# A change to a kernel

A Trainium2 kernel in Tile. Each change is traced through the code before it is run; then its result is given, and at the end why.

## The inputs

From the reference program:

~~~python
D_MODEL = 1024
BATCH = 1
SEQ = 512
DEPTH = 2
DEC_BATCH = 8
DEC_SEQ = 8
PAST_LEN = 4096
PAGE_SIZE = 128
N_MIXERS = 4
ALPHA = (2 * DEPTH) ** 0.25
BETA = (8 * DEPTH) ** -0.25
LN_EPS = 1e-5
RMS_EPS = 1e-5
S5_WIDTH = D_MODEL
S5_GROUP = 16
S5_GROUPS = S5_WIDTH // S5_GROUP
S5_STATE = 64
POOL_WIDTH = D_MODEL
POOL_WINDOWS = (2, 4, 8, 16)
POOL_GROUP = POOL_WIDTH // len(POOL_WINDOWS)
POOL_BUF = max(POOL_WINDOWS) - 1
CMLP_WIDTH = D_MODEL
CMLP_CHUNK = 128
CMLP_HEADS = 4
CMLP_HEAD_DIM = CMLP_WIDTH // CMLP_HEADS
SSD_INNER = 2 * D_MODEL
SSD_HEAD_DIM = 64
SSD_HEADS = SSD_INNER // SSD_HEAD_DIM
SSD_STATE = 128
SSD_GROUPS = 4
SSD_CONV = 4
SSD_CHUNK = 128
SSD_CONV_DIM = SSD_INNER + 2 * SSD_GROUPS * SSD_STATE
SSD_PROJ = SSD_INNER + SSD_CONV_DIM + SSD_HEADS
PEER_HEADS = 8
PEER_NKEYS = 128
PEER_EXPERTS = PEER_NKEYS * PEER_NKEYS
PEER_TOPK = 16
PEER_QDIM = 256
PEER_HALF = PEER_QDIM // 2
PEER_BLOCK = 128
kernel_name = 'hybrid_s5_pool_gmlp_ssd_peer_step'
~~~

The reference program's inputs, by name, type and shape:

~~~text
x_prompt: float32 [1, 512, 1024]
x_sample: float32 [8, 8, 1024]
state_s5_re: float32 [8, 64, 64]
state_s5_im: float32 [8, 64, 64]
state_pool: float32 [8, 15, 1024]
state_ssd_conv: float32 [8, 3, 3072]
state_ssd: float32 [8, 32, 64, 128]
s5_w_in: float32 [1024, 1024]
s5_a_re: float32 [64, 64]
s5_a_im: float32 [64, 64]
s5_log_dt: float32 [64]
s5_b_re: float32 [64, 64, 16]
s5_b_im: float32 [64, 64, 16]
s5_c_re: float32 [64, 16, 64]
s5_c_im: float32 [64, 16, 64]
s5_d: float32 [1024]
s5_w_glu: float32 [1024, 1024]
s5_b_glu: float32 [1024]
s5_w_out: float32 [1024, 1024]
pool_w_in: float32 [1024, 1024]
pool_w_grp: float32 [4, 256, 256]
pool_scale: float32 [1024]
pool_w_out: float32 [1024, 1024]
cmlp_w_in: float32 [1024, 2048]
cmlp_b_in: float32 [2048]
cmlp_ln_g: float32 [1024]
cmlp_ln_b: float32 [1024]
cmlp_w_s: float32 [4, 128, 128]
cmlp_b_s: float32 [4, 128]
cmlp_w_out: float32 [1024, 1024]
ssd_w_in: float32 [1024, 5152]
ssd_conv_w: float32 [4, 3072]
ssd_conv_b: float32 [3072]
ssd_dt_bias: float32 [32]
ssd_a_log: float32 [32]
ssd_d: float32 [32]
ssd_norm_g: float32 [2048]
ssd_w_out: float32 [2048, 1024]
ln1_g: float32 [2, 1024]
ln1_b: float32 [2, 1024]
ln2_g: float32 [2, 1024]
ln2_b: float32 [2, 1024]
peer_w_q: float32 [2, 1024, 2048]
peer_keys: float32 [2, 8, 2, 128, 128]
peer_u: float32 [2, 16384, 1024]
peer_v: float32 [2, 16384, 1024]
~~~

## The kernel

This version passes the check below. Parts that the changes do not touch are left out, as marked.

~~~python
from contextlib import ExitStack
import numpy as np
import concourse.bass as bass
import concourse.tile as tile
from concourse import mybir
F32 = mybir.dt.float32
F32R = mybir.dt.float32r
F16 = mybir.dt.float16
I32 = mybir.dt.int32
U32 = mybir.dt.uint32
AF = mybir.ActivationFunctionType
OP = mybir.AluOpType
X = mybir.AxisListType.X
PSUM = bass.MemoryType.PSUM
DRAM = bass.MemoryType.DRAM
D = 1024
KD = 8
SEQ = 512
NB = 8
TS = 64
NT = SEQ + TS
NC = 72
ND = 384
NX = 640
ALPHA = float(4.0 ** 0.25)
EPS = 1e-5
MAGIC = 12582912.0
GS = 16384.0
STEP = -1.0
NG = 12
CR0, CR, GC, PRE = -10.0, (4.5, 6.8), (2.0, 2.0), 1
NPO = 36
XB, WS, WG = 5, (3, 2), 3
PA, HB = 6, 3
SW = 0.55
BT, GB, HC, PW = 1, 32, 2.0, (1,)
GE, S3, S4 = 0.98, 90, 4
VL = (43, 44, 45)
ORDER = [a for a in range(128) if (a + 1) * NPO // 128 > a * NPO // 128]
ORDER += [a for a in range(128) if a not in ORDER]
OFF = [0, 16, 24, 29, 33, 36, 38, 40] + list(range(42, 50))
class Weights:
    def __init__(self, k, pool, srcs):
        self.k, self.pool, self.srcs = k, pool, srcs
        self.raw, self.hl = {}, {}
        self.nl = self.nh = self.ns = self.nu = 0
    def load(self, n):
        while self.nl < min(n, len(self.srcs)):
            src, nk = self.srcs[self.nl][:2]
            t = self.pool.tile([128, KD, 128], F32, name="wr", bufs=3)
            self.k.nc.sync.dma_start(t[:, :nk], src)
            self.raw[self.nl] = t[:, :nk]
            self.nl += 1
    def high(self, n):
        while self.nh < min(n, len(self.srcs)):
            self.load(self.nh + 1)
            nk = self.srcs[self.nh][1]
            h = self.pool.tile([128, KD, 128], F32R, name="wh", bufs=2)
            self.k.nc.scalar.activation(h[:, :nk], self.raw[self.nh], AF.Copy)
            self.hl[self.nh] = [h]
            self.nh += 1
    def split(self, n):
        self.high(n)
        while self.ns < min(n, len(self.srcs)):
            nk = self.srcs[self.ns][1]
            h, l = self.hl[self.ns][0], self.pool.tile([128, KD, 128], F32R, name="wl", bufs=2)
            e = self.k.nc.gpsimd if self.srcs[self.ns][2:] else self.k.nc.vector
            e.tensor_tensor(l[:, :nk], self.raw.pop(self.ns), h[:, :nk].bitcast(F32), op=OP.subtract)
            self.hl[self.ns].append(l)
            self.ns += 1
    def next(self, ahead=1):
        self.split(self.nu + 1)
        self.load(self.nu + 3)
        w = self.hl.pop(self.nu)
        self.nu += 1
        return w
    def next_raw(self):
        if self.nh > self.nu:
            return None
        self.load(self.nu + 3)
        w = self.raw.pop(self.nu)
        self.nu += 1
        self.nh = self.ns = self.nu
        return w
    def ahead(self, low=True):
        self.high(self.nu + 1)
        if low:
            self.split(self.nu + 1)
        self.load(self.nu + 3)
class Columns:
    def __init__(self, main):
        self.main, self.tail = main, None
    def __getitem__(self, i):
        p, k, cols = i
        a, b = cols.start or 0, cols.stop
        return self.main[p, k, a:b] if b <= ND else self.tail[p, k, a - ND:b - ND]
class K:
    def __init__(self, tc, I, O, dbg=None):
        self.tc, self.nc, self.I, self.O, self.dbg = tc, tc.nc, I, O, dbg or {}
        self.st, self.pre = {}, []
    def mm(self, out, lhsT, rhs, start, stop):
        self.nc.tensor.matmul(out, lhsT, rhs, start=start, stop=stop)
    def split(self, h, l, src):
        self.nc.scalar.activation(h, src, AF.Copy)
        self.nc.vector.tensor_tensor(l, src, h.bitcast(F32), op=OP.subtract)
    def pool(self, st, name, **kw):
        kw = dict(bufs=1, side="right", reuse_waits="tile") | kw
        return st.enter_context(self.tc.tile_pool(name=name, **kw))
    def ps(self):
        return self.psa.tile([128, 512], F32, name="pa")
    def psB(self):
        return self.psb.tile([128, 512], F32, name="pb")
    def run(self):
        with ExitStack() as ctx:
            self.ctx = ctx
            tc, nc, I = self.tc, self.nc, self.I
            ctx.enter_context(tc.manual_schedule())
            P = lambda name, bufs=1, **kw: ctx.enter_context(tc.tile_pool(name=name, bufs=bufs, **kw))
            self.const = P("const")
            wp = P("wp")
            self.psa = P("psa", 6, space=PSUM)
            self.psb = P("psb", 2, space=PSUM)
            self.dram = P("dram", 1, space=DRAM)
            srcs = [(I["w_in"][m], KD) for m in range(KD)] + [(I["w_glu"][m], KD) for m in range(KD)]
            for layer in range(2):
                if layer:
                    srcs += [(I["pw_in"][m], KD) + ("pool",) * (m in PW) for m in range(KD)] + [(I["w_grp"][m], 2) for m in range(KD)]
                srcs += [(I["w_q"][layer, c], KD, "pool") for c in range(16)] + [(I["U"][layer, a], KD) + ("pool",) * (a == ORDER[0]) for a in ORDER]
            self.W = Weights(self, wp, srcs)
            self.consts()
            self.pt = self.passthrough()
            for layer in range(2):
                self.s5() if layer == 0 else self.pool_mixer()
                self.peer(layer)
    def consts(self):
        nc, c = self.nc, self.const
        V, G = nc.vector, nc.gpsimd
        it = c.tile([128, 128], I32, name="it")
        G.iota(it, pattern=[[1, 128]], base=0, channel_multiplier=-1)
        self.ident = c.tile([128, 128], F32, name="ident")
        V.tensor_scalar(self.ident, it, 0.0, None, op0=OP.is_equal)
        self.diag = c.tile([128, 16], F32, name="diag")
        V.tensor_scalar(it[:, :16], it[:, :16], 15, None, op0=OP.bitwise_and)
        V.tensor_scalar(self.diag, it[:, :16], 0.0, None, op0=OP.is_equal)
    def route_consts(self, c):
        nc = self.nc
        V, G = nc.vector, nc.gpsimd
        it2 = c.tile([128, 16], I32, name="it2")
        G.iota(it2, pattern=[[1, 16]], base=0, channel_multiplier=0)
        self.off = c.tile([128, 2, 16], F16, name="off")
        for r in range(16):
            G.memset(self.off[:, 0, r:r + 1], float(OFF[r]))
            G.memset(self.off[:, 1, r:r + 1], float(OFF[r] - (OFF[r - 1] if r else 0)))
        self.iota16 = c.tile([128, 16], F16, name="iota16")
        V.tensor_copy(self.iota16, it2)
    def passthrough(self):
        nc, I, O = self.nc, self.I, self.O
        Q = nc.sync
        z = self.zp.tile([128, 512], F32, name="zero")
# ... lines 160 to 168 left out
        yield
        for b in range(NB):
            Q.dma_start(O["ssd_s"][b].rearrange("h p n -> (h p) n"), I["state_ssd"][b].rearrange("h p n -> (h p) n"))
            yield
    def proj(self, outs, w, xh, xl, nk=KD, k0=0, ks=None):
        h, l = w
        for k in ks or range(nk):
            for i, (a, b) in enumerate(((h, xh), (h, xl), (l, xh))):
                for o, sl in outs:
                    self.mm(o, a[:, k, :], b[:, k0 + k, sl], k == 0 and i == 0, k == nk - 1 and i == 2)
    def exp_(self, out, x, p, tag):
        V = self.nc.vector
        n = x.shape[1]
        m, r, q = (p.tile([128, n], F32, name=f"{tag}{i}") for i in range(3))
        ti = p.tile([128, n], I32, name=f"{tag}i")
# ... lines 184 to 194 left out
    def sincos(self, sn, cs, ang, p):
        V = self.nc.vector
        n = ang.shape[1]
        m, r, z, s, c = (p.tile([128, n], F32, name=f"sc{i}") for i in range(5))
# ... lines 199 to 214 left out
        yield V.scalar_tensor_tensor(c, c, -0.5, z, op0=OP.add, op1=OP.mult)
        V.scalar_tensor_tensor(cs, s, -2.0, s, op0=OP.mult, op1=OP.mult)
        yield V.tensor_scalar(c, c, 1.0, None, op0=OP.add)
        V.tensor_scalar(cs, cs, 1.0, None, op0=OP.add)
        yield V.scalar_tensor_tensor(sn, s, 2.0, c, op0=OP.mult, op1=OP.mult)
    def s5(self):
        tc, nc, I, O = self.tc, self.nc, self.I, self.O
        V, G, A, S = nc.vector, nc.gpsimd, nc.scalar, nc.sync
        R0, R1, R2, R3, R4, LB, L0, L1 = (ExitStack() for _ in range(8))
        p0 = self.pool(R0, "s5a")
        p1 = self.pool(R1, "s5b")
        p2 = self.pool(R2, "s5c")
        small = lambda n: p2.tile([128, 64], F32, name=n)
        ldt, lr, li = small("ldt"), small("lr"), small("li")
        A.dma_start(ldt, I["ldt"]); A.dma_start(lr, I["lam_r"]); A.dma_start(li, I["lam_i"])
        b1, b2, c1, c2 = (p2.tile([128, 64, 16], F32, name=k) for k in ("b1", "b2", "c1", "c2"))
        xH = p2.tile([128, KD, NT], F32R, name="x0H"); xL = p2.tile([128, KD, NT], F32R, name="x0L")
        xraw = {}
        def xload(k):
            xraw[k] = p2.tile([128, NT], F32, name="xraw", bufs=XB)
            S.dma_start(xraw[k], I["xT0"][:, k, :])
# ... lines 236 to 239 left out
        PW = p0.tile([128, 9, 2, 64], F32, name="PW")
        CL = p1.tile([128, 64, 9, 16], F32, name="CL")
        BT = LB.enter_context(tc.tile_pool(name="s5t", bufs=1, reuse_waits="tile")).tile([128, 64, 128], F32, name="BT")
        bb = p1.tile([128, 64, 16], F32, name="bb")
        U8 = p1.tile([128, 64, NC], F32, name="U8")
        tg = p2.tile([128, 4, 9, 16], F32, name="tg")
        bc = lambda a: a[:, :, None].to_broadcast([128, a.shape[1], 16])
        def cmul(E, outr, outi, ar, ai, b_r, b_i, t):
            E.tensor_tensor(outr, ar, b_r, op=OP.mult)
            E.tensor_tensor(t, ai, b_i, op=OP.mult)
            E.tensor_tensor(outr, outr, t, op=OP.subtract)
            E.tensor_tensor(outi, ar, b_i, op=OP.mult)
            E.tensor_tensor(t, ai, b_r, op=OP.mult)
            E.tensor_tensor(outi, outi, t, op=OP.add)
        def powered(E, jobs, a, b, last):
            def args(e, w):
                n, k = e.stop - e.start, len(range(9)[w])
                sh = [128, n, k, 16]
                pw = [PW[:, w, r, e].rearrange("p s e -> p e s")[:, :, :, None].to_broadcast(sh) for r in range(2)]
                return pw, [t[:, e, None, :].to_broadcast(sh) for t in (a, b)]
            todo = [(o, t) + args(e, w) for o, t, e, w in jobs]
# ... lines 261 to 266 left out
        def params():
            dt, mag, ang, sn, cs, lad = (small(k) for k in ("dt", "mag", "ang", "sn", "cs", "lad"))
            den, t1, t2 = (small(k) for k in ("den", "t1", "t2"))
            V.tensor_tensor(den, lr, lr, op=OP.mult)
# ... lines 271 to 280 left out
            ex = self.exp_(mag, lad, p2, "e")
            for i, _ in enumerate(self.sincos(sn, cs, ang, p2)):
                next(ex, None)
                if i % 3 == 2:
                    yield
            for _ in ex:
                pass
            V.memset(PW[:, 0, 0, :], 1.0)
            V.memset(PW[:, 0, 1, :], 0.0)
            V.tensor_tensor(PW[:, 1, 0, :], mag, cs, op=OP.mult)
            V.tensor_tensor(PW[:, 1, 1, :], mag, sn, op=OP.mult)
            yield
            tmp = p2.tile([128, 4, 8, 16], F32, name="BL", bufs=4).rearrange("p a b c -> p a (b c)")[:, :, :64]
            for b in (1, 2, 4):
                sh = [128, b, 64]
                cmul(V, PW[:, b + 1:2 * b + 1, 0, :], PW[:, b + 1:2 * b + 1, 1, :],
                     PW[:, b:b + 1, 0, :].to_broadcast(sh), PW[:, b:b + 1, 1, :].to_broadcast(sh),
                     PW[:, 1:b + 1, 0, :], PW[:, 1:b + 1, 1, :], tmp[:, :b, :])
                yield
            im = slice(64, 128)
            G.tensor_scalar(c1[im], c1[im], -1.0, None, op0=OP.mult)
            G.tensor_scalar(b2[im], b2[im], -1.0, None, op0=OP.mult)
            def taps(E, e0, t):
                e = slice(e0, e0 + 4)
                powered(E, [(CL[:, e], t, e, slice(0, 9))], c1, c2, OP.subtract)
            for e0 in range(0, 4 * NG, 4):
                taps(G, e0, tg)
            lbr, lbi = PW[:, 1, 0, :], PW[:, 1, 1, :]
            fr, fi, lm = sn, cs, mag
            V.tensor_scalar(lm, lbr, 1.0, None, op0=OP.subtract)
            V.tensor_tensor(t2, lbi, li, op=OP.mult)
# ... lines 312 to 319 left out
            for h in range(2):
                e = slice(32 * h, 32 * h + 32)
                BL = p2.tile([128, 4, 8, 16], F32, name="BL", bufs=4)
# ... lines 323 to 330 left out
            def turn(q, BL):
                for i in range(2):
                    o = self.psB()
                    for a in range(4):
                        nc.tensor.transpose(o[:, 128 * a:128 * a + 128], BL[i][:, a].rearrange("p s j -> p (s j)"), self.ident)
                    e = 8 * q + 4 * i
                    A.activation(BT[:, e:e + 4, :].rearrange("p a b -> p (a b)"), o, AF.Copy)
            last = None
            for q in range(8):
                BL, tb = ([p2.tile([128, 4, n, 16], F32, name=k, bufs=m)[:, :, :8] for _ in range(2)] for k, n, m in (("BL", 8, 4), ("tb", 9, 2)))
# ... lines 341 to 348 left out
            for e0 in range(4 * NG, 64, 4):
                taps(V, e0, p2.tile([128, 4, 9, 16], F32, name="tb", bufs=2))
                yield
        par = params()
        for k in range(KD):
            self.split(xH[:, k, :], xL[:, k, :], xraw[k])
            if k + XB < KD:
                xload(k + XB)
# ... lines 357 to 361 left out
            if k == 0:
                self.W.split(1)
            next(par)
        du = self.dram.tile([D, NT], F32, name="du")
        duv = du.rearrange("(g j) (s c) -> s j g c", j=16, s=8)
        for m in range(KD):
            w = self.W.next()
            o = [self.ps(), self.ps()]
            self.proj([(o[q][:, :288], slice(288 * q, 288 * q + 288)) for q in range(2)], w, xH, xL)
            self.W.ahead()
            uT = p2.tile([128, NT], F32, name="xraw", bufs=XB)
            for q in range(2):
                A.activation(uT[:, 288 * q:288 * q + 288], o[q][:, :288], AF.Copy)
            A.dma_start(du[128 * m:128 * m + 128, :], uT)
            for _ in range(3):
                next(par, None)
            if m % 4 == 3:
                g = slice(8 * (m - 3), 8 * m + 8)
# ... lines 380 to 383 left out
        R2.close()
        p2 = self.pool(R2, "s5d")
        HS = p2.tile([128, 73, 2, 32], F32, name="HS")
        SS = p2.tile([128, 8, 2, 32], F32, name="SS")
        S.dma_start(HS[:, :8].rearrange("p a b c -> p (a b c)"), I["h0"])
        G.memset(HS[:, 8], 0.0)
        dk = p2.tile([128, 32], F32, name="dk"); dm = p2.tile([128, 32, 16], F32, name="dm")
        S.dma_start(dk, I["s5_d"])
        G.tensor_tensor(dm, self.diag[:, None, :].to_broadcast([128, 32, 16]), dk[:, :, None].to_broadcast([128, 32, 16]), op=OP.mult)
        p3 = self.pool(R3, "s5e")
        Tb = [p3.tile([128, 16, 128], F32, name=f"T{q}") for q in range(3)]
        for q in range(3):
            G.memset(Tb[q], 0.0)
        def toeplitz(q):
            BR = p3.tile([128, 2, 8, 4, 16], F32, name="BR")
# ... lines 399 to 401 left out
            KT = p3.tile([128, 8, 128], F32, name="KT", bufs=2)
# ... lines 403 to 425 left out
        H2 = self.pool(R4, "s5h").tile([128, 73, 2, 32], F32, name="H2")
        AP = p2.tile([128, 8, 2, 2, 32], F32, name="AP")
        tap = p2.tile([128, 4, 32], F32, name="tap")
        for h in range(2):
            rows, e = slice(64 * h, 64 * h + 64), slice(32 * h, 32 * h + 32)
            G.tensor_copy(AP[rows, 0, 0], PW[rows, 8, 0:1, e].to_broadcast([64, 2, 32]))
            G.tensor_scalar(AP[rows, 0, 1, 0], PW[rows, 8, 1, e], -1.0, None, op0=OP.mult)
            G.tensor_copy(AP[rows, 0, 1, 1], PW[rows, 8, 1, e])
        for b in (1, 2, 4):
            sh = [128, b, 32]
# ... lines 436 to 439 left out
        def swap(sl):
            for ri in range(2):
                for par in range(2):
                    d, s = H2[64 * ri:64 * ri + 64, sl, par], HS[64 * par:64 * par + 64, sl, ri]
                    if ri == par:
                        A.activation(d, s, AF.Copy)
                    else:
                        S.dma_start(d, s)
        def steps(jobs):
            ws = []
            for dst, h, si, a1, a2 in jobs:
                n = h.shape[1]
                hr = h[:, :, ::-1, :]
                w1, w2 = (p2.tile([128, 8, 2, 32], F32, name=k, bufs=2) for k in ("w1", "w2"))
# ... lines 454 to 463 left out
        H = HS[:, 9:].rearrange("p (b r) k g -> p b r k g", r=8)
# ... lines 465 to 474 left out
        dy = self.dram.tile([D, 8, NC], F32, name="dy")
        gp_ = L0.enter_context(tc.tile_pool(name="s5g", bufs=1, reuse_waits="tile"))
        gg = gp_.tile([128, KD, NT], F32, name="gg")
        bgl = gp_.tile([128, KD], F32, name="bgl")
        HF = gp_.tile([128, 9, 2, 32], F32, name="HF")
        S.dma_start(bgl, I["s5_b_glu"])
        yT = {}
        def yload(m, p, n=2):
            yT[m] = p.tile([128, NT], F32, name="yT", bufs=n)
            S.dma_start(yT[m], dy[128 * m:128 * m + 128].rearrange("d t c -> d (t c)"))
        def gelu(m):
            A.activation(gg[:, m, :], yT.pop(m), AF.Gelu_apprx_tanh)
# ... lines 487 to 525 left out
        per = self.per = self.ctx.enter_context(tc.tile_pool(name="per", bufs=1, side="right", reuse_waits="tile"))
        self.x34 = per.tile([128, 2, D], F32, name="x34")
        self.xH, self.xL = (Columns(per.tile([128, KD, ND], F32R, name=n)) for n in ("xH", "xL"))
        self.x_tile()
        self.tails()
        oH, oL = self.xH, self.xL
        pw = self.pool(R0, "s5w")
        p5 = L1.enter_context(tc.tile_pool(name="s5f", bufs=1, reuse_waits="tile"))
        gH = p5.tile([128, KD, NT], F32R, name="gH"); gL = p5.tile([128, KD, NT], F32R, name="gL")
        for m in range(KD):
# ... lines 536 to 538 left out
            if m >= 2:
                gelu(m)
            self.split(gH[:, m], gL[:, m], gg[:, m, :])
            if m == 1:
                self.W.split(self.W.nu + 2)
        self.route_consts(per)
        def states():
            hf = HF.rearrange("p a r g -> p (a r) g")
            for a0, n in ((0, 2), (2, 4), (6, 4), (10, 4), (14, 4)):
# ... lines 548 to 550 left out
                hT = p5.tile([32, 4, 128], F32, name="hT", bufs=2)
# ... lines 552 to 557 left out
        def gate(m, o):
            s_ = p5.tile([128, 8, NC], F32, name="sg", bufs=2)
            for q in range(2):
                A.activation(s_[:, 4 * q:4 * q + 4, :].rearrange("p a b -> p (a b)"), o[q][:, :288], AF.Sigmoid, bias=bgl[:, m:m + 1])
            og = p5.tile([128, NC, 8], F32, name="og", bufs=2)
            V.tensor_tensor(og.rearrange("p c s -> p s c"), gg[:, m, :].rearrange("p (s c) -> p s c", s=8), s_, op=OP.mult)
            ogf = og.rearrange("p c s -> p (c s)")
            for c in (slice(0, ND), slice(ND, SEQ)):
                self.split(oH[:, m, c], oL[:, m, c], ogf[:, TS + c.start:TS + c.stop])
            self.split(oH[:, m, SEQ:NX].rearrange("p (r t) -> p r t", r=2), oL[:, m, SEQ:NX].rearrange("p (r t) -> p r t", r=2),
                       ogf[:, None, :TS].to_broadcast([128, 2, TS]))
        last = None
        for m in range(KD):
            outs = lambda o: [(o[q][:, :288], slice(288 * q, 288 * q + 288)) for q in range(2)]
            if m < 2:
                if m == 0:
                    first = [(self.W.next(), [self.ps(), self.ps()]) for _ in range(2)]
                    for ks in (range(2), range(2, 4), range(4, 6)):
                        for w, o in first:
                            self.proj(outs(o), w, gH, gL, ks=ks)
                w, o = first[m]
                self.proj(outs(o), w, gH, gL, ks=range(6, KD))
            else:
                w, o = self.W.next(), [self.ps(), self.ps()]
                self.proj(outs(o), w, gH, gL)
            self.W.ahead()
            if last:
                gate(*last)
# ... lines 586 to 590 left out
            if m > 1:
                next(fin, None)
            if m == 6:
                self.out_split(WS[0], pw)
# ... lines 595 to 599 left out
    def x_tile(self):
        self.x012 = self.per.tile([128, 3, D], F32, name="x012")
    def tails(self):
        for t, n in ((self.xH, "xHt"), (self.xL, "xLt")):
            t.tail = self.per.tile([128, KD, NX - ND], F32R, name=n)
    def X(self, tt):
        return self.x012[:, tt] if tt < 3 else self.x34[:, tt - 3]
    def x_load(self, src):
        self.nc.sync.dma_start(self.x012, src[:, :3])
        self.nc.sync.dma_start(self.x34, src[:, 3:])
    def x_store(self, dst):
        self.nc.sync.dma_start(dst[:, :3], self.x012)
        self.nc.sync.dma_start(dst[:, 3:], self.x34)
    def out_load(self, wsrc, layer, p):
        def part(i):
            t = p.tile([128, 512], F32, name="wor", bufs=6)
            self.nc.sync.dma_start(t, wsrc[i // KD, i % KD])
            return t
        parts = [part(i) for i in range(6)]
        ln = self.ln_load("ln1", layer, *(p.tile([128, D], F32, name=n) for n in ("gain", "bias")))
        self.wo = part, parts, ln, {}, p
    def out_split(self, n, p):
        part, parts, ln, hl, _ = self.wo
        while len(hl) < min(n, 16):
            i = len(hl)
            h = p.tile([128, 512], F32R, name=f"woh{i}")
            l = p.tile([128, 512], F32R, name=f"wol{i}")
            self.split(h, l, parts[i])
            hl[i] = (h, l)
            if len(parts) < 16:
                parts.append(part(len(parts)))
    def out_proj(self, layer):
        nc, I = self.nc, self.I
        oH, oL = self.xH, self.xL
        st = ExitStack()
        p = self.pool(st, f"wo{layer}")
        part, parts, ln, hl, _ = self.wo
        def res(tt):
# ... lines 638 to 653 left out
    def ln_load(self, name, layer, gain, bias):
        nc, I = self.nc, self.I
        nc.sync.dma_start(gain, I[name + "_g"][layer:layer + 1, :].to_broadcast([128, D]))
        nc.sync.dma_start(bias, I[name + "_b"][layer:layer + 1, :].to_broadcast([128, D]))
        return gain, bias
    def stats(self, tt, half, p):
        if half == 0:
            self.st[tt] = p.tile([128, 2, 6], F32, name=f"st{tt}")
        self.nc.vector.bn_stats(self.st[tt][:, half, :], self.X(tt)[:, 512 * half:512 * half + 512])
    def layer_norm(self, tt, ln, p):
        V = self.nc.vector
        x = self.X(tt)
        v = p.tile([128, 5], F32, name="rs", bufs=2)
# ... lines 667 to 677 left out
    def early(self, a, b):
        w, o = self.W.next(), self.ps()
        self.proj([(o[:, :b - a], slice(a, b))], w, self.xH, self.xL)
        self.pre.append((w, o, a, b))
        if len(self.pre) == 1:
            self.W.ahead()
    def projected(self):
        if self.pre:
            w, o, a, b = self.pre.pop(0)
            c, d = (b, NX) if a == 0 else (0, a)
            outs = [(self.ps()[:, :d - c], slice(c, d))]
            self.proj(outs, w, self.xH, self.xL)
            outs.insert(0 if a == 0 else 1, (o[:, :b - a], slice(a, b)))
        else:
            outs = [(self.ps()[:, :b - a], slice(a, b)) for a, b in ((0, ND), (ND, NX))]
            self.proj(outs, self.W.next(), self.xH, self.xL)
        return outs
    def finish(self, res, ln, p, then, transposed):
        V = self.nc.vector
        tiles = (4, 0, 1, 2)
        mv = p.tile([128, 4, 2], F32, name="mv")
        v, y, t = (p.tile([128, 4], F32, name=n) for n in ("v4", "y4", "t4"))
        yi = y.bitcast(I32)
        tr = {}
        if transposed:
            self.tails()
            tr[3] = self.transpose_x(3)
            next(tr[3])
        for i, tt in enumerate(tiles):
            for _ in res(tt) if tt < 3 else ():
# ... lines 708 to 715 left out
        big = [lambda x=self.X(tt), i=i: V.scalar_tensor_tensor(x, x, mv[:, i, 0:1], ln[0], op0=OP.subtract, op1=OP.mult)
               for i, tt in enumerate(tiles)]
        big += [lambda: next(tr[3])] * 2 if transposed else []
        for f in ops:
            f()
            if big:
                big.pop(0)()
        for i, tt in enumerate(tiles):
# ... lines 724 to 726 left out
            if transposed:
                tr[tt] = self.transpose_x(tt, True)
                next(tr[tt])
                if tt == 1:
                    for _ in tr[4]:
                        pass
        if transposed:
            self.early(ND, NX)
            for tt in range(3):
                for _ in tr[tt]:
                    pass
    def norms(self, res, ln, p, then, transposed, beside):
        prev = iter(())
        def rest(tt):
            yield from self.layer_norm(tt, ln, p)
            then(tt)
            if transposed:
                yield from self.transpose_x(tt)
        for _ in res(0):
            pass
        for tt in range(5):
            a, b = rest(tt), res(tt + 1) if tt < 4 else iter(())
            for i, _ in enumerate(a):
                if beside:
                    next(b, None)
                if i in (0, 5, 7):
                    next(prev, None)
                if i == 11:
                    break
# ... lines 756 to 759 left out
            if transposed and tt > 2:
                self.early(0, ND)
            prev = a
        for _ in prev:
            pass
    def transpose_x(self, tt, wide=False):
        cols = slice(128 * tt, 128 * tt + 128)
        q = []
        for k0 in (0, 4):
            q.append(self.ps() if wide else self.psB())
            for k in range(4):
                self.nc.tensor.transpose(q[-1][:, 128 * k:128 * k + 128], self.X(tt)[:, 128 * (k0 + k):128 * (k0 + k) + 128], self.ident)
            self.nc.scalar.activation(self.xH[:, k0:k0 + 4, cols], q[-1].rearrange("p (k t) -> p k t", k=4), AF.Copy)
        yield
        for k0, o in zip((0, 4), q):
            h = self.xH[:, k0:k0 + 4, cols]
            yield self.nc.vector.tensor_tensor(self.xL[:, k0:k0 + 4, cols], o.rearrange("p (k t) -> p k t", k=4), h.bitcast(F32), op=OP.subtract)
    def pool_mixer(self):
        tc, nc, I, O = self.tc, self.nc, self.I, self.O
        V, G, A, S = nc.vector, nc.gpsimd, nc.scalar, nc.sync
        st, st2 = ExitStack(), ExitStack()
        po_ = self.pool(st, "pmo")
        oH, oL = self.xH, self.xL
        sc = po_.tile([128, KD], F32, name="sc")
        S.dma_start(sc, I["pool_scale"])
        p = self.pool(st2, "pm")
        cp = p.tile([128, KD, 16 + SEQ], F32, name="cp")
        cs = p.tile([128, KD, NB, 24], F32, name="cs")
        sp = p.tile([128, KD, NB, 15], F32, name="sp")
        ci = p.tile([128, 16], I32, name="ci")
        G.iota(ci, pattern=[[1, 16]], base=1, channel_multiplier=0)
        S.dma_start(sp, I["pool_st"])
        S.dma_start(O["pool_s"][:, 0:7, :], I["state_pool"][:, 8:15, :])
        G.memset(cp[:, :, :16], 0.0)
        G.memset(cs[:, :, :, 0:1], 0.0)
        G.tensor_copy(cs[:, :, :, 1:16], sp)
        cf = p.tile([128, 16], F32, name="cf")
        rc = p.tile([128, 4, 16], F32, name="rc")
# ... lines 798 to 801 left out
        pH = p.tile([128, KD, NT], F32R, name="pH"); pL = p.tile([128, KD, NT], F32R, name="pL")
        def windows(g, m0, nm):
            ms, out = slice(m0, m0 + nm), []
            for buf, n, dst0 in ((cp, SEQ, 0), (cs, 8, SEQ)):
                sh = [128, 2, 16 + SEQ] if buf is cp else [128, 2, NB, 24]
                src, cut = buf[:, ms], lambda t, a, b: t[:, :, a:b] if buf is cp else t[:, :, :, a:b]
                cur = src
                for j in range(g + 1):
                    d = 1 << j
                    lo = 16 - ((2 << g) - (2 << j))
                    nx = p.tile(sh, F32, name=f"win{dst0}", bufs=2)[:, :nm]
                    V.tensor_tensor(cut(nx, lo, 16 + n), cut(cur, lo, 16 + n), cut(cur, lo - d, 16 + n - d), op=OP.add)
                    cur = nx
                po = p.tile([128, 2, n] if buf is cp else [128, 2, NB, n], F32, name=f"po{dst0}", bufs=2)[:, :nm]
                V.scalar_tensor_tensor(po, cut(cur, 16, 16 + n), 1.0 / (2 << g), cut(src, 16, 16 + n), op0=OP.mult, op1=OP.subtract)
                if buf is cp:
                    t = p.tile([128, 2, 16], F32, name="po16", bufs=2)[:, :nm]
                    V.tensor_tensor(t, cur[:, :, 16:32], rc[:, g:g + 1, :].to_broadcast([128, nm, 16]), op=OP.mult)
                    V.tensor_tensor(po[:, :, :16], t, src[:, :, 16:32], op=OP.subtract)
                else:
                    po = po.rearrange("p m b t -> p m (b t)")
                w_ = n if buf is cp else TS
                sp_ = pH[:, ms, dst0:dst0 + w_], pL[:, ms, dst0:dst0 + w_], po
                out.append(lambda sp_=sp_: self.split(*sp_))
            return out
        late = []
        for m in range(KD):
            outs = self.projected()
            self.W.ahead()
            (a, _), (b, _) = outs
            A.activation(cp[:, m, 16:16 + ND], a, AF.Copy)
            A.activation(cp[:, m, 16 + ND:], b[:, :SEQ - ND], AF.Copy)
            A.activation(cs[:, m, :, 16:], b[:, SEQ - ND:NT - ND].rearrange("p (b t) -> p b t", b=NB), AF.Copy)
            for f in late:
                f()
            late = windows(m // 2, m - 1, 2) if m % 2 and m < 7 else windows(3, 6, 1) if m == 6 else []
        def rows():
            for sample, n in ((False, 16), (True, TS)):
                row = p.tile([TS, D], F32, name="row", bufs=1)
                for h in range(2):
                    o = self.ps()
                    for a in range(4):
                        m = 4 * h + a
                        t = cp[:, m, SEQ:]
                        if sample:
                            t = p.tile([128, TS], F32, name="rt", bufs=2)
                            G.tensor_copy(t.rearrange("p (b t) -> p b t", b=NB), cs[:, m, :, 16:])
                        nc.tensor.transpose(o[:n, 128 * a:128 * a + 128], t, self.ident)
                    A.activation(row[:n, 512 * h:512 * h + 512], o[:n, :], AF.Copy)
                if not sample:
                    S.dma_start(O["pool_p"][0], row[1:16, :])
                else:
                    for b in range(NB):
                        S.dma_start(O["pool_s"][b, 7:15, :], row[8 * b:8 * b + 8, :])
        self.out_load(I["pw_out"], 1, po_)
        for m in range(KD):
            if m == WG:
                late = windows(3, 7, 1)
            if m == 5:
                for f in late:
                    f()
            if m == 6:
                rows()
                self.out_split(WS[1], po_)
            w = self.W.next()
            o = [self.ps(), self.ps()]
            self.proj([(o[0][:, :ND], slice(0, ND)), (o[1][:, :NT - ND], slice(ND, NT))], w, pH, pL, nk=2, k0=2 * (m // 2))
            self.W.ahead()
            s_ = sc[:, m:m + 1]
            for t, c in ((o[0][:, :ND], slice(0, ND)), (o[1][:, :SEQ - ND], slice(ND, SEQ))):
                A.activation(oH[:, m, c], t, AF.Copy, scale=s_)
                V.scalar_tensor_tensor(oL[:, m, c], t, s_, oH[:, m, c].bitcast(F32), op0=OP.mult, op1=OP.subtract)
            o2 = o[1][:, None, SEQ - ND:NT - ND].to_broadcast([128, 2, TS])
            h2, l2 = (t[:, m, SEQ:NX].rearrange("p (r t) -> p r t", r=2) for t in (oH, oL))
            A.activation(h2, o2, AF.Copy, scale=s_)
            V.scalar_tensor_tensor(l2, o2, s_, h2.bitcast(F32), op0=OP.mult, op1=OP.subtract)
        st2.close()
        self.out_proj(1)
        st.close()
    def peer(self, layer):
        tc, nc, I = self.tc, self.nc, self.I
        V, G, A, S = nc.vector, nc.gpsimd, nc.scalar, nc.sync
        st, rt, rk, rq, ct, lg = (ExitStack() for _ in range(6))
        pg = self.pool(st, "pg")
        gidx = pg.tile([128, 192], I32, name="gidx")
        ggate = pg.tile([128, 192], F32, name="ggate")
        acc = pg.tile([128, 2, D], F32, name="acc")
        pgr = []
        gs = self.gather(layer, pg, pgr, gidx, ggate, acc)
        GD = self.dram.tile([8, 128, 128, 32], F32, name=f"GD{layer}")
        SD = self.dram.tile([128, 128, ND], F32, name=f"SD{layer}")
        XD = self.dram.tile([128, 3, D], F32, name=f"XD{layer}")
        p2 = self.pool(rt, "pr2")
        S.dma_start(XD, self.x012)
        xT = self.per.tile([128, KD, ND], F32, name="x012")
        G.tensor_tensor(xT, self.xH.main.bitcast(F32), self.xL.main.bitcast(F32), op=OP.add)
        pr = self.pool(rk, "pr")
        it = pr.tile([128, 128], I32, name="it")
        G.iota(it, pattern=[[1, 128]], base=0, channel_multiplier=0)
        self.iota8 = p2.tile([128, 128, 8], F16, name="iota8")
        A.activation(self.iota8, it[:, :, None].to_broadcast([128, 128, 8]), AF.Copy)
        tops_ = [[pr.tile([128, 2, 5, 4, 16] if q < 2 else [128, 5, 8, 16], dt, name=f"{n}{q}") for q in (0, 2)]
                 for n, dt in (("tv", F32), ("ti", U32))]
        tv, ti = (lambda tt, c, t=t: t[0][:, c // 4, tt, c % 4] if c < 8 else t[1][:, tt, c - 8] for t in tops_)
        LG = ExitStack()
        kept, pv, pe2, place, Gt, vraw = {}, [], [], [], {}, {}
        def begin():
            pv.append(self.pool(LG, "pv", side="left"))
            return pv[0]
        def ending(i):
            if i in VL:
                vload(VL.index(i))
        self.gready, self.half, self.scored = False, 0, 0
        ps2 = self.pool(rk, "st2")
        bg = self.routing(tops_, p2, pr, ps2, rk, gidx, ggate, GD, kept, begin, ending)
        pq = self.pool(rq, "pq")
        keys = {}
        self.zp = pq
        def kload(q):
            keys[q] = pq.tile([128, 4, 128], F32, name="keys", bufs=2)
            S.dma_start(keys[q], I["keysT"][layer][:, 4 * q:4 * q + 4])
        kload(0)
        kload(1)
        def scores(c, q):
            o = [self.psB(), self.psB()]
            sc = pq.tile([128, 5, 128], F32, name="sc", bufs=3)
            for tt in range(5):
                d = o[tt // 4][:, 128 * (tt % 4):128 * (tt % 4) + 128]
                self.mm(d, q[:, 128 * tt:128 * tt + 128], keys[c // 4][:, c % 4, :], True, True)
            A.activation(sc[:, :4].rearrange("p a b -> p (a b)"), o[0], AF.Copy)
            A.activation(sc[:, 4], o[1][:, :128], AF.Copy)
            return sc
        def tops(c, sc):
            self.top16([(sc[:, tt], tv(tt, c), ti(tt, c)) for tt in range(5)])
        prev = prev2 = None
        for c in range(16):
            outs = self.projected()
            self.W.ahead()
            if layer == 0:
                next(self.pt, None)
            if prev:
                s_ = (c - 1, scores(c - 1, prev))
                if c % 4 == 0 and c < 12:
                    kload(c // 4 + 1)
            q = pq.tile([128, NX], F32, name="q", bufs=2)
            for o, cols in outs:
                A.activation(q[:, cols], o, AF.Copy)
            if prev2:
                tops(*prev2)
                self.scored = c - 2
                for _ in range(PA):
                    if self.half or next(bg) == STEP:
                        break
            prev2 = s_ if prev else None
# ... lines 956 to 960 left out
        rq.close()
        pgr.append(self.pool(lg, "grow", side="left"))
        NA = 4
        def gtile(a):
            if a // NA not in Gt:
                t = place[0][:, D * (a // NA % 2):D * (a // NA % 2) + D].rearrange("p (k a t) -> p k a t", k=8, t=32)
                a0 = a // NA * NA
                S.dma_start(t.rearrange("p k a t -> p k (a t)"), GD[:, :, a0:a0 + NA, :].rearrange("k b a t -> b k (a t)"))
                Gt[a // NA] = t
            return Gt[a // NA][:, :, a % NA, :]
        def vload(n):
            if n < 128 and n not in vraw:
                t = pv[0].tile([128, D], F32, name="vr", bufs=3)
                S.dma_start(t, I[f"peer_v{layer}"][128 * n:128 * n + 128, :])
                vraw[n] = t
                if n > 2:
                    gtile(n)
# ... lines 978 to 980 left out
        def spill():
            n, o = last
            g = p2.tile([128, ND], F32, name="g", bufs=2)
            A.activation(g, o[:, :ND], AF.Gelu_apprx_tanh)
            A.dma_start(SD[ORDER[n]], g)
        while not done or NP < NPO:
# ... lines 987 to 989 left out
            if w is None:
                self.proj([(o[:, :ND], slice(0, ND))], self.W.next(), self.xH, self.xL)
            else:
                for k in range(KD):
                    self.mm(o[:, :ND], w[:, k, :], xT[:, k, :], k == 0, k == KD - 1)
            if last:
                spill()
# ... lines 997 to 1000 left out
            while gcredit >= 1:
                next(gs, None)
                gcredit -= 1
                credit -= 1.25
                pulled += 1
            while credit > 0 and not done:
                c = next(bg, None)
                if c is None:
                    done = True
                elif c == STEP:
                    break
                else:
                    credit -= c
        self.W.ahead()
        spill()
        pass
        before = pulled
        rt.close()
        pe = self.pool(ct, "pe")
        pe2.append(self.pool(ct, "pe2"))
        place.append(self.per.tile([128, 3 * D], F32, name="x012"))
        gtile(0)
# ... lines 1023 to 1027 left out
        def gload(n):
            nonlocal nsd
            if n < 128 and seq[n][0] == "s" and seq[n][1] not in sraw:
                g = place[0][:, 2 * D + ND * (nsd % 2):2 * D + ND * (nsd % 2) + ND]
                nsd += 1
                S.dma_start(g, SD[seq[n][1]])
                sraw[seq[n][1]] = g
        def vsplit(n):
            if n < 128 and n not in vhl:
                h = pe.tile([128, D], F32R, name="vh", bufs=2)
                l = pe.tile([128, D], F32R, name="vl", bufs=2)
                self.split(h, l, vraw[n])
                vhl[n] = (h, l)
        def sstep():
            w = self.W.next()
            o = self.psB()
            self.proj([(o[:, :ND], slice(0, ND))], w, self.xH, self.xL)
            self.W.ahead()
            g = pe.tile([128, ND], F32, name="g", bufs=PRE + 1)
            A.activation(g, o[:, :ND], AF.Gelu_apprx_tanh)
            return g
        def weights(n, g, between=lambda: None):
            a = seq[n][1]
            v = g.rearrange("p (k t) -> p k t", k=12)
            V.tensor_tensor(v[:, :8], v[:, :8], gtile(a), op=OP.mult)
            V.tensor_tensor(v[:, 8], v[:, 8], kept[1][a // 64][:, a % 64], op=OP.mult)
            V.tensor_tensor(v[:, 9:], v[:, 9:], kept[0][:, :, a], op=OP.mult)
            wh = pe2[0].tile([128, ND], F32R, name="wwh", bufs=2); wl = pe2[0].tile([128, ND], F32R, name="wwl", bufs=2)
            A.activation(wh, g, AF.Copy)
            between()
            V.tensor_tensor(wl, g, wh.bitcast(F32), op=OP.subtract)
            return wh, wl
        def pull(most):
            nonlocal pulled
            while most and pulled < min(nsteps, before + (nsteps - before) * share / (total * GE)):
                next(gs)
                pulled += 1
                most -= 1
        def vprod(ns, ws):
            for tt in range(3):
                ts = slice(128 * tt, 128 * tt + 128)
                for n, (wh, wl) in zip(ns, ws):
                    h, l = vhl[n]
                    for i, (a, b) in enumerate(((wh, h), (wh, l), (wl, h))):
                        for q in range(2):
                            self.mm(ab[2 * tt + q], a[:, ts], b[:, 512 * q:512 * q + 512], n == 0 and i == 0, n == 127 and i == 2)
# ... lines 1074 to 1087 left out
        def ffn(tt):
            for h in range(2):
                xs = self.X(tt)[:, 512 * h:512 * h + 512]
                o = ab[2 * tt + h] if tt < 3 else acc[:, tt - 3, 512 * h:512 * h + 512]
                yield V.scalar_tensor_tensor(xs, xs, ALPHA, o, op0=OP.mult, op1=OP.add)
                yield self.stats(tt, h, pe)
        def tile3():
            yield from ffn(3)
            self.ln_load("ln2", layer, *ln)
            yield
            yield
            yield from self.layer_norm(3, ln, pe)
            out(3)
        def tile4():
            t = pgr[0].tile([128, D], F32, name="grow", bufs=5)
            for q in range(2):
                S.dma_start(t[64 * q:64 * q + 64], acc[64 - 64 * q:128 - 64 * q, 1])
            for _ in range(S4):
                yield
            yield V.scalar_tensor_tensor(t, self.X(4), ALPHA, t, op0=OP.mult, op1=OP.add)
            yield V.tensor_tensor(self.X(4), t, acc[:, 1], op=OP.add)
            for h in range(2):
                yield self.stats(4, h, pe)
        three, four = tile3(), None
        for n in range(128):
# ... lines 1113 to 1130 left out
            if pulled == nsteps and four is None:
                for _ in gs:
                    pass
                four = tile4()
            if pulled > 257 + GB and n >= S3:
                next(three, None)
            if four:
                for _ in range(S4):
                    next(four, None)
        for g in (three, four):
            for _ in g:
# ... lines 1142 to 1149 left out
    def top16(self, sets):
        V = self.nc.vector
        for s, v, i in sets:
            V.max(v[:, 0:8], s)
        for s, v, i in sets:
            V.max_index(i[:, 0:8], v[:, 0:8], s)
        for s, v, i in sets:
            V.match_replace(s, v[:, 0:8], s, -3.0e38)
        for s, v, i in sets:
            V.max(v[:, 8:16], s)
        for s, v, i in sets:
            V.max_index(i[:, 8:16], v[:, 8:16], s)
    def routing(self, tops, p, pr, p2, rk, gidx, ggate, GD, kept, begin, ending):
        nc = self.nc
        V, A, S = nc.vector, nc.scalar, nc.sync
        st = ExitStack()
        out = [pr.tile([128, 5, 128], F32, name=n) for n in ("i1", "i2", "gate")]
# ... lines 1167 to 1176 left out
        for u in range(2):
            f = p2.tile([128, 128], F32, name="idf")
# ... lines 1179 to 1189 left out
        iT = p.tile([128, 2, ND], F16, name="iT")
        gT = p.tile([128, 2, ND], F16, name="gT")
# ... lines 1192 to 1205 left out
        sh = [128, 2, 128, 8]
        ph = self.pool(st, "hots")
        stgs = kept[0] = begin().tile([128, 3, 128, 32], F32, name="stg")
        bcs = lambda t, i: t[:, :, None, 8 * i:8 * i + 8].to_broadcast(sh)
        def hots(i):
            t = ph.tile([128, 3, 128, 8], F16, name="BA", bufs=HB)
            V.tensor_tensor(t[:, 0::2], self.iota8[:, None].to_broadcast(sh), bcs(iT, i), op=OP.is_equal)
            return t
        def gated(i, t):
            V.tensor_tensor(t[:, 1:], t[:, 2:].to_broadcast(sh), bcs(gT, i), op=OP.mult)
        ready = []
        for i in range(47 + HB):
# ... lines 1218 to 1222 left out
            if j >= 0:
                if j % 4 == 0:
                    if j // 4 == 8:
                        kept[1] = [self.per.tile([128, 64, 32], F32, name=n) for n in ("xHt", "xLt")]
# ... lines 1227 to 1247 left out
    def stage2(self, tv, ti, p, out):
        nc = self.nc
        V, A = nc.vector, nc.scalar
        nt, nh = tv.shape[1], tv.shape[2] // 2
        n8 = nt * nh
        T = lambda n, w, dt=F32: p.tile([128, 10, w], dt, name=n)[:, :n8]
        v = tv.rearrange("p t (h s) k -> p (t h) s k", s=2)
        ids = p.tile([128, 10, 2, 16], F16, name="ids")[:, :n8]
# ... lines 1256 to 1279 left out
        rep, hot, prod = (p.tile([128, 10, 16, 16], F16, name=k)[:, :n8] for k in ("rep", "hot", "prod"))
# ... lines 1281 to 1285 left out
        def total(t, o):
            n = 16
            while n > 2:
                n //= 2
                V.tensor_tensor(t[:, :, :, :n], t[:, :, :, :n], t[:, :, :, n:2 * n], op=OP.add)
                yield 0.6 * x * n / 8
            V.tensor_tensor(o, *(flat(t[:, :, :, i]) for i in (0, 1)), op=OP.add)
# ... lines 1293 to 1313 left out
    def gather(self, layer, p, pr, gidx, ggate, acc):
        nc, I = self.nc, self.I
        V, A = nc.vector, nc.scalar
        act = p.tile([128, 192], F32, name="gact")
        def rows(table, u, j):
            t = pr[0].tile([128, D], F32, name="grow", bufs=5)
            nc.gpsimd.indirect_dma_start(out=t, out_offset=None, in_=table,
                                         in_offset=bass.IndirectOffsetOnAxis(ap=gidx[:, 128 * u + j:128 * u + j + 1], axis=0))
            return t
        def first(u, j):
            t = rows(I[f"peer_u{layer}"], u, j)
            V.scalar_tensor_tensor(t, t, 1.0, self.X(3 + u), op0=OP.mult, op1=OP.mult, accum_out=act[:, 128 * u + j:128 * u + j + 1])
        def second(u, j):
            t = rows(I[f"peer_v{layer}"], u, j)
            w = act[:, 128 * u + j:128 * u + j + 1]
            if j == 0:
                V.tensor_scalar(acc[:, u], t, w, None, op0=OP.mult)
            else:
                V.scalar_tensor_tensor(acc[:, u], t, w, acc[:, u], op0=OP.mult, op1=OP.add)
# ... lines 1333 to 1349 left out
def prep(inputs):
    a = {k: np.asarray(v) for k, v in inputs.items()}
    C = np.ascontiguousarray
    X = np.concatenate([a["x_prompt"][0], a["x_sample"].reshape(TS, D)], 0)
    r = {}
    Xs = np.concatenate([X[SEQ:], X[:SEQ]], 0)
    r["xT0"] = C(Xs.reshape(NC, 8, KD, 128).transpose(3, 2, 1, 0).reshape(128, KD, NT))
    X2 = np.concatenate([X, X[SEQ:]], 0)
    r["x0"] = C(X2.reshape(5, 128, D).transpose(1, 0, 2))
    wu = lambda w: C(w.reshape(w.shape[0] // 128, 128, w.shape[1] // 128, 128).transpose(2, 1, 0, 3))
    wv = lambda w: C(w.reshape(KD, 128, 2, 512).transpose(2, 0, 1, 3))
    r["w_in"] = wu(a["s5_w_in"]); r["w_glu"] = wu(a["s5_w_glu"]); r["w_out"] = wv(a["s5_w_out"])
    pe = lambda v: v.reshape((32, 2) + v.shape[1:]).transpose((2, 1, 0) + tuple(range(3, v.ndim + 1))).reshape((64, 64) + v.shape[2:])
    two = lambda u, v: C(np.concatenate([pe(u), pe(v)], 0))
    r["lam_r"], r["lam_i"] = (two(a[k], a[k]) for k in ("s5_a_re", "s5_a_im"))
    ldt = np.repeat(a["s5_log_dt"][:, None], 64, 1)
    r["ldt"] = two(ldt, ldt)
    br, bi, cr, ci = a["s5_b_re"], a["s5_b_im"], a["s5_c_re"].transpose(0, 2, 1), a["s5_c_im"].transpose(0, 2, 1)
    r["b1"], r["b2"], r["c1"], r["c2"] = two(br, bi), two(bi, br), two(cr, ci), two(ci, cr)
    h0 = np.stack([a["state_s5_re"], a["state_s5_im"]], 1).reshape(NB, 2, 32, 128)
    r["h0"] = C(h0.transpose(3, 0, 1, 2).reshape(128, NB * 64))
    col = lambda v: C(v.reshape(KD, 128).T)
    r["s5_b_glu"] = col(a["s5_b_glu"])
    r["s5_d"] = C(np.broadcast_to(a["s5_d"].reshape(32, 2, 1, 16), (32, 2, 4, 16)).reshape(32, 128).T)
    r["pw_in"], r["pw_out"] = wu(a["pool_w_in"]), wv(a["pool_w_out"])
    r["w_grp"] = C(np.concatenate([wu(w) for w in a["pool_w_grp"]], 0))
    r["pool_scale"] = col(a["pool_scale"])
    r["pool_st"] = C(a["state_pool"].reshape(NB, 15, KD, 128).transpose(3, 2, 0, 1))
    r["w_q"] = np.stack([wu(w) for w in a["peer_w_q"]])
    r["keysT"] = C(a["peer_keys"].reshape(2, 16, 128, 128).transpose(0, 3, 1, 2))
    r["U"] = C(a["peer_u"].reshape(2, 128, 128, KD, 128).transpose(0, 1, 4, 3, 2))
    for i in range(2):
        r[f"peer_u{i}"], r[f"peer_v{i}"] = C(a["peer_u"][i]), C(a["peer_v"][i])
    r["state_pool"] = C(a["state_pool"])
    for n in ("ln1_g", "ln1_b", "ln2_g", "ln2_b", "state_ssd_conv", "state_ssd"):
        r[n] = C(a[n])
    return r
OUTS = {
    "y": (128, 5, D), "s5_re_p": (1, 64, 64), "s5_im_p": (1, 64, 64), "pool_p": (1, 15, D),
    "conv_p": (1, 3, 3072), "ssd_p": (1, 32, 64, 128), "s5_re_s": (NB, 64, 64), "s5_im_s": (NB, 64, 64),
    "pool_s": (NB, 15, D), "conv_s": (NB, 3, 3072), "ssd_s": (NB, 32, 64, 128),
}
def kernel(**inputs):
    import concourse.bacc as bacc
    from concourse.bass_utils import run_bass_kernel_spmd
    arrays = prep(inputs)
    nc = bacc.Bacc("TRN2", target_bir_lowering=False, num_devices=1)
    I = {n: nc.dram_tensor("in_" + n, v.shape, mybir.dt.from_np(v.dtype), kind="ExternalInput").ap() for n, v in arrays.items()}
    O = {n: nc.dram_tensor("out_" + n, v, F32, kind="ExternalOutput").ap() for n, v in OUTS.items()}
# ... lines 1399 to 1401 left out
    g = {n: r["out_" + n] for n in OUTS}
    y = g["y"].transpose(1, 0, 2).reshape(NX, D)
    return (y[:SEQ].reshape(1, SEQ, D), y[SEQ:NT].reshape(NB, 8, D), g["s5_re_p"], g["s5_im_p"], g["pool_p"], g["conv_p"],
            g["ssd_p"], g["s5_re_s"], g["s5_im_s"], g["pool_s"], None, g["conv_s"], g["ssd_s"])
~~~

## The check

Each version is built for the chip and then run in the instruction-level simulator with its race detector on. The run must end, and the outputs must be finite and agree with the reference within bounds. A version can fail by a data race, a semaphore race, a deadlock, NaN or inf, wrong values, a read of memory that it has not written, or a refusal by the build. The simulator fills memory that was never written with NaN and refuses most reads of bytes that still belong to an earlier tile. Tile gives a tile its slot at its first write; tiles of one tag take their slots in the order in which the code first writes them, while other ready work may be reordered; a deadlock over slots is found when the kernel is built. The race detector takes semaphore waits and drains, with what follows from them, as order. Queue order serves between TensorE's matmuls and transposes, except in the row-tile case below; on another engine it does not order a compute instruction's write after an earlier compute instruction's read, whatever the distance. It also counts as data races, when nothing orders them, two engines on one PSUM bank and 32-partition quadrant, reads included; two matmuls from different row tiles of one tiling mode into one bank and quadrant; and two Pool instructions in which different Q7 cores both read or both write the same 16 partitions, the cores being counted from each operand's start partition. A wait on an engine's compute instruction covers its earlier compute instructions. Most reads of SBUF or PSUM bytes last written under another tensor's name are refused, padding included.

## Change 1, to the kernel above

~~~diff
--- before.py
+++ after.py
@@ -34,7 +34,8 @@
 PA, HB = 6, 3
 SW = 0.55
 BT, GB, HC, PW = 1, 32, 2.0, (1,)
-GE, S3, S4 = 0.98, 90, 4
+GW, WA = (2, 4), (6, 7)
+GE, S3, S4 = 0.98, 100, 4
 VL = (43, 44, 45)
 ORDER = [a for a in range(128) if (a + 1) * NPO // 128 > a * NPO // 128]
 ORDER += [a for a in range(128) if a not in ORDER]
@@ -124,7 +125,7 @@
             srcs = [(I["w_in"][m], KD) for m in range(KD)] + [(I["w_glu"][m], KD) for m in range(KD)]
             for layer in range(2):
                 if layer:
-                    srcs += [(I["pw_in"][m], KD) + ("pool",) * (m in PW) for m in range(KD)] + [(I["w_grp"][m], 2) for m in range(KD)]
+                    srcs += [(I["pw_in"][m], KD) + ("pool",) * (m in PW) for m in range(KD)]
                 srcs += [(I["w_q"][layer, c], KD, "pool") for c in range(16)] + [(I["U"][layer, a], KD) + ("pool",) * (a == ORDER[0]) for a in ORDER]
             self.W = Weights(self, wp, srcs)
             self.consts()
@@ -824,6 +825,9 @@
                 sp_ = pH[:, ms, dst0:dst0 + w_], pL[:, ms, dst0:dst0 + w_], po
                 out.append(lambda sp_=sp_: self.split(*sp_))
             return out
+        gr = p.tile([128, KD, 2, 128], F32, name="gr")
+        gH, gL = (p.tile([128, KD, 2, 128], F32R, name=n) for n in ("gH", "gL"))
+        S.dma_start(gr, I["w_grp"].rearrange("m p k c -> p m k c"))
         late = []
         for m in range(KD):
             outs = self.projected()
@@ -835,6 +839,11 @@
             for f in late:
                 f()
             late = windows(m // 2, m - 1, 2) if m % 2 and m < 7 else windows(3, 6, 1) if m == 6 else []
+            if m in GW:
+                ms = slice(4 * GW.index(m), 4 * GW.index(m) + 4)
+                self.split(gH[:, ms], gL[:, ms], gr[:, ms])
+        rt = p.tile([128, KD, NB, 8], F32, name="rt")
+        G.tensor_copy(rt, cs[:, :, :, 16:])
         def rows():
             for sample, n in ((False, 16), (True, TS)):
                 row = p.tile([TS, D], F32, name="row", bufs=1)
@@ -844,8 +853,7 @@
                         m = 4 * h + a
                         t = cp[:, m, SEQ:]
                         if sample:
-                            t = p.tile([128, TS], F32, name="rt", bufs=2)
-                            G.tensor_copy(t.rearrange("p (b t) -> p b t", b=NB), cs[:, m, :, 16:])
+                            t = rt[:, m].rearrange("p b t -> p (b t)")
                         nc.tensor.transpose(o[:n, 128 * a:128 * a + 128], t, self.ident)
                     A.activation(row[:n, 512 * h:512 * h + 512], o[:n, :], AF.Copy)
                 if not sample:
@@ -863,10 +871,10 @@
             if m == 6:
                 rows()
                 self.out_split(WS[1], po_)
-            w = self.W.next()
             o = [self.ps(), self.ps()]
-            self.proj([(o[0][:, :ND], slice(0, ND)), (o[1][:, :NT - ND], slice(ND, NT))], w, pH, pL, nk=2, k0=2 * (m // 2))
-            self.W.ahead()
+            self.proj([(o[0][:, :ND], slice(0, ND)), (o[1][:, :NT - ND], slice(ND, NT))], (gH[:, m], gL[:, m]), pH, pL, nk=2, k0=2 * (m // 2))
+            if m in WA:
+                self.W.ahead()
             s_ = sc[:, m:m + 1]
             for t, c in ((o[0][:, :ND], slice(0, ND)), (o[1][:, :SEQ - ND], slice(ND, SEQ))):
                 A.activation(oH[:, m, c], t, AF.Copy, scale=s_)
~~~

### Trace

1. The hunks in order.
- Constants: `GW, WA = (2, 4), (6, 7)` are new; `S3` goes from 90 to 100.
- `srcs`: the eight `w_grp` entries leave the `Weights` stream (tags `wr`, `wh`, `wl`).
- `pool_mixer`: new tiles `gr` (F32), `gH` and `gL` (F32R), each [128, 8, 2, 128], in pool `p` ("pm"), with one load of `gr` on sync.
- First loop: at m = 2 and m = 4 the halves 0:4 and 4:8 are split from `gr`.
- `rt` becomes one [128, 8, 8, 8] tile filled by one Pool copy, and `rows` reads slices of it.
- Second loop: `self.W.next()` is dropped, `proj` takes `(gH[:, m], gL[:, m])`, and `ahead` runs only at m = 6 and 7.

2. Is the stream index still aligned? Layer 1 now lists 8 `pw_in`, 16 `w_q`, then `U`. The first loop takes 8 items through `projected`, so the second loop begins with `nu` on `w_q[1, 0]`. Its `ahead` calls run `high(nu + 1)`, `split(nu + 1)` and `load(nu + 3)`, all bounded by while loops. The `ahead` at m = 7 of the first loop already did this, so those at 6 and 7 add nothing. Three `wr` slots hold the items `nu` to `nu + 2`. Items stay aligned with their consumers.

3. Is the load shaped correctly? In `prep`, `wu(w)` of a 256 by 256 group gives (2, 128, 2, 128), and four of them concatenate to (8, 128, 2, 128) = m p k c. The rearrangement to p m k c matches `gr`, and the partition comes from dim 0. The destination row is 8·2·128 contiguous elements, and the last source dim is a contiguous run of 128. The operand is legal.

4. Who writes `gH` and `gL` before `proj`? At m = 2, `GW.index(2)` = 0 gives `ms` = 0:4; at m = 4 it gives 4:8. All eight are written before the second loop. In `split`, ScalarE writes `h`, then VectorE reads `gr` and `h.bitcast(F32)`, all in SBUF with equal shapes. For m = 0, `a[:, k, :]` of `gH[:, 0]` is [128, 128] for k = 0, 1, with `nk=2` and `k0=0`; for m = 5, `k0` = 4; for m = 7, `k0` = 6. These are the former indices.

5. Does `rt` read written data? The copy follows the first loop in the code, so `cs[:, m, :, 16:]` is written for m = 0..7. Source and destination are [128, 8, 8, 8] SBUF operands, legal for Pool. `rt[:, m]` flattens to 64 columns, giving a transpose into `o[:64, ...]`. The Pool write becomes a tracked dependency of the transposes. It holds.

6. Does `S3 = 100` strand `three`? The closing `for g in (three, four)` drains both generators. The later start leaves 28 trips before that drain, and the condition `pulled > 257 + GB` is unchanged. No printed tile reuse depends on the value 90.

7. Space is the remaining question: the new tiles add 3·8192 bytes per partition, and `rt` goes from 2·256 = 512 to 2048. The growth is 24576 + 1536 = 26112 bytes. The total at `pool_mixer`, per partition:
- const: `it` 512, `ident` 512, `diag` 64 = 1088.
- wp: `wr` 3·4096, `wh` 2·4096, `wl` 2·4096 = 28672.
- per: `x34` 8192, `xH` and `xL` mains 2·12288, `x012` 12288, tails 2·8192 = 61440; route constants 64 + 64 + 32 = 160. Sum 61600.
- pmo: `sc` 32, `wor` 6·2048 = 12288, `gain` and `bias` 8192, `woh0`, `woh1`, `wol0`, `wol1` 4·2048 = 8192. Sum 28704.

8. Pool pm before the change: `cp` 8·528·4 = 16896; `cs` 6144; `sp` 3840; `ci`, `cf`, `rc` 64 + 64 + 256 = 384; `pH` and `pL` 36864; `win0` 2·4224 = 8448; `win512` 2·1536 = 3072; `po0` 2·4096 = 8192; `po512` 1024; `po16` 256; `row` 4096; `rt` 512. The sum is 89728. Lines 798 to 801 are left out, and any tile there could only add.

9. Total before: 1088 + 28672 + 61600 + 28704 + 89728 = 209792. The Trainium skill's SBUF page gives trn2 224 KiB active per partition, about 208 KiB (212992) after the descriptor scratch. The old kernel fits with 3200 bytes to spare. One more `woh`/`wol` pair would cost 4096, which agrees with `WS[1]` being 2.

10. Total after: 209792 + 26112 = 235904 bytes. That is 22912 above 212992, and still 6528 above the full 229376 bytes of physical SRAM, so the conclusion does not depend on the size of the scratch.

11. Could some counted tiles share room? The `srcs` removal frees nothing: `wr`, `wh` and `wl` keep their shapes for the other weights. `pmo` is open around `pm` (`st2.close()` comes before `st.close()`), and `out_load(I["pw_out"], 1, po_)` and `out_split(WS[1], po_)` fill it while `pH` and `gH` are still needed. `per` lives for the whole kernel and holds its tags. Without `offset=`, different tags have separate slots in a pool; the code reuses room by repeating names, as with `x012`, `xHt` and `BL`. `gr`, `gH`, `gL` and `rt` carry names used nowhere else in pm.

12. Does the same accounting suit another phase? The s5 front has const and wp 29760, `PW` 4608, s5b 59392, `BT` 32768. In s5c, `x0H` and `x0L` take 36864, `b1` to `c2` 16384, `xraw` 11520, `tg` 2304, `BL` 8192, `tb` 4608, and the small tiles about 6000. The sum is near 212400, just below 212992. Counting tag slots additively is consistent with the passing version filling SBUF.

13. Weighing: the index, write-before-read and legality questions close. The space excess is fixed at build and does not depend on any schedule. Only an allocator that overlaps distinct live tags could avoid it, and nothing printed suggests one. The forecast is that the build will refuse the kernel for lack of SBUF when pool pm is placed.

Verdict before the run: the build refuses it (chance of passing: 6 in 100).

### Result

The version was refused by the build.

~~~text
ValueError: Not enough space for pool "pm" with 113.125 kb per partition, max_allocated=0 in MemoryType.SB. There was 90.59375 kb per partition left
  Pool allocated at kernel.py:109
  line 1408, in kernel: K(tc, I, O).run()
  line 115, in run: with ExitStack() as ctx:
~~~

## Trying a fix

Step 10 found this fault. The refused 113.125 kb for "pm" is 115840 bytes, exactly step 8's 89728 plus step 7's 26112; the 90.59375 kb left is 92768. A repair must save 23072 bytes: `gr`, `gH` and `gL` need room already allocated.

~~~diff
--- before.py
+++ after.py
@@ -35,5 +35,5 @@
 SW = 0.55
 BT, GB, HC, PW = 1, 32, 2.0, (1,)
-GW, WA = (2, 4), (6, 7)
+WA = (6, 7)
 GE, S3, S4 = 0.98, 100, 4
 VL = (43, 44, 45)
@@ -826,7 +826,8 @@
                 out.append(lambda sp_=sp_: self.split(*sp_))
             return out
-        gr = p.tile([128, KD, 2, 128], F32, name="gr")
-        gH, gL = (p.tile([128, KD, 2, 128], F32R, name=n) for n in ("gH", "gL"))
-        S.dma_start(gr, I["w_grp"].rearrange("m p k c -> p m k c"))
+        gr = [po_.tile([128, 4, 2, 128], F32, name=n) for n in ("gain", "bias")]
+        gH, gL = (t.tail.rearrange("p m (k c) -> p m k c", k=2) for t in (oH, oL))
+        for i in range(2):
+            S.dma_start(gr[i], I["w_grp"][4 * i:4 * i + 4].rearrange("m p k c -> p m k c"))
         late = []
         for m in range(KD):
@@ -840,7 +841,7 @@
                 f()
             late = windows(m // 2, m - 1, 2) if m % 2 and m < 7 else windows(3, 6, 1) if m == 6 else []
-            if m in GW:
-                ms = slice(4 * GW.index(m), 4 * GW.index(m) + 4)
-                self.split(gH[:, ms], gL[:, ms], gr[:, ms])
+        for i in range(2):
+            ms = slice(4 * i, 4 * i + 4)
+            self.split(gH[:, ms], gL[:, ms], gr[i])
         rt = p.tile([128, KD, NB, 8], F32, name="rt")
         G.tensor_copy(rt, cs[:, :, :, 16:])
~~~

Pool pm falls to 89728 + 1536 = 91264 bytes, 1504 under the room left. `gr` borrows `gain` and `bias` until the splits; `gH` and `gL` occupy the tails, dead after the last `projected` and overwritten per `m` only after that `proj`. The later `ln_load` waits for the splits, which need no later sync load, so no cycle appears. The main risks are left-out lines and faults that the refusal hid, such as `S3` or the views. Chance of passing: 83 in 100.

The patched version passed the check.

The run confirms that pm now fits and that values and order hold, though the patched version was not run on a chip. It cures the fault: `gr` takes the slots of `gain` and `bias`, and `gH` and `gL` take the tails. It gives up the splits at m = 2 and 4 and the single load; both splits now follow the last `projected`, and `ln_load` waits for them.

## Why change 1 failed

The rule that decides is in the message: a pool must fit whole in what the open pools leave. The code supplies the sizes, each tag taking its largest tile times its `bufs`. Before the change the group weights passed through the `wr`, `wh` and `wl` slots that the other weights already pay for, so they cost `pm` nothing.

On a chip. The build refuses this version, so no program exists and nothing reaches a chip.

The trace in hindsight. The forecast was right and the cause is the real one; steps 7 to 10 decided it. The message settles step 8's doubt: lines 798 to 801 add no tile space to `pm`.

Step 9, "3200 bytes to spare": the message gives 92768 left, so 3040. Step 10, "22912 above 212992": the shortfall is 23072. Both miss by 160 bytes outside `pm`, whose source the message does not name. If the open pools take those bytes, step 10's 6528 is short by the same 160. Step 11, "`per` lives for the whole kernel": it is opened late in `s5`, though it is open at `pool_mixer`. That step looked for sharing only as the code stood; the patched version shows that dead tails and tags not yet filled could hold the weights.

Step 12 rests partly on left-out lines and a guess, "about 6000". The patched version does not test step 4's early splits, which it moves.

To carry over. When a change adds or enlarges tiles, as in making streamed weights resident, count each tag of the pool placed without `offset=` at its largest tile times its `bufs` and compare the sum with what the open pools leave, for this pool and for each pool opened while it is open. A tile under a tag already there costs only what it adds to that product. Removing entries from a stream frees no space while its slots keep their shape for other users.
